# A change to a kernel

A Trainium2 kernel in raw Bass. Each change is traced through the code before it is run; then its result is given, and at the end why.

## The inputs

From the reference program:

~~~python
D_MODEL = 1024
BATCH = 1
SEQ = 256
DEPTH = 1
CHUNK = 64
N_MEM = 256
A_HEADS = 8
A_HEAD_DIM = 64
A_WIDTH = A_HEADS * A_HEAD_DIM
DECAY_LORA = 64
AAA_LORA = 64
GATE_LORA = 128
LNX_EPS = 64e-5
B_BLOCKS = 8
B_WIDTH = 512
B_BLOCK_DIM = B_WIDTH // B_BLOCKS
B_CONV = 4
LRU_C = 8.0
X_HEADS = 4
X_HEAD_DIM = D_MODEL // X_HEADS
D_FF = 2816
FFN_CONV = 3
NORM_EPS = 1e-6
RWKV_COLS = 3 * A_WIDTH + DECAY_LORA + AAA_LORA + GATE_LORA
P_IN = RWKV_COLS + 2 * B_WIDTH + 2 * D_MODEL
DEPTH_2 = 2
Q_BLOCK = 128
EPS = 1e-6
NEG_INF = -1e30
ROPE_THETA = 500000.0
RET_THETA = 10000.0
RET_HEADS = 4
RET_DK = 64
RET_DV = 128
MLA_HEADS = 8
MLA_Q_RANK = 256
MLA_KV_RANK = 128
MLA_NOPE = 64
MLA_ROPE = 32
MLA_DV = 64
DIFF_HEADS = 4
DIFF_HD = 64
DIFF_ROT = DIFF_HD // 4
N_BRANCH = 3
BRANCH_WIDTH = 512
CROSS_HEADS = 4
CROSS_HD = D_MODEL // CROSS_HEADS
IN_WIDTH = sum(IN_SPLITS)
_drawn_inputs = setup_inputs
def setup_inputs(seed=0):
    out = dict(first_inputs(seed))
    for name, value in second_inputs(seed + 1).items():
        if name != "x":
            out[name + "_2"] = value
    return out
def setup_inputs(seed=0):
    import zlib
    import numpy as np
    out = dict(_drawn_inputs(seed))
    spreads = {}
    factors = {'k_k': 7.45,
     'lnx_b': 3.18,
     'b_rg_a': 8.0,
     'b_rg_x': 8.0,
     'norm_x_g': 5.622,
     'norm_mem_g': 3.348,
     'ffn_conv_b': 2.949,
     'mla_q_norm_2': 8.0,
     'mla_kv_norm_2': 4.313,
     'diff_lambda_2': 5.016}
    for name, (base, spread) in spreads.items():
        noise = np.random.default_rng([zlib.crc32(name.encode()), seed]).standard_normal(out[name].shape)
        drawn = base * np.exp(spread * noise) if base else spread * noise
        out[name] = __import__('jax').numpy.asarray(drawn.astype(out[name].dtype))
    for name, factor in factors.items():
        out[name] = (out[name] * factor).astype(out[name].dtype)
    return out
~~~

## The kernel

This version passes the check below. Parts that the changes do not touch are left out, as marked.

~~~python
import math
from contextlib import ExitStack
import numpy as np
import concourse.bass as bass
from concourse import mybir
F32 = mybir.dt.float32
F32R = mybir.dt.float32r
I32 = mybir.dt.int32
ALU = mybir.AluOpType
ACT = mybir.ActivationFunctionType
AX = mybir.AxisListType
MUL, ADD, SUB, MAX, MIN = ALU.mult, ALU.add, ALU.subtract, ALU.max, ALU.min
T = 256
# ... lines 14 to 22 stand in the diff
PI = math.pi
class Count:
    def __init__(self, sem):
        self.sem, self.n, self.at, self.known = sem, 0, {}, False
    def done(self, *names):
        self.n += 1
        for name in names:
            self.at[name] = self.n
        return self.sem, 1
    def mark(self, *name):
        self.at[name] = self.n
    def now(self):
        return self.sem, self.n
    def after(self, *name):
        return self.sem, self.at[name] if self.known else 1
    def restart(self):
        self.n, self.known = 0, True
class Banks:
    def __init__(self, tensors):
        self.tensors, self.ended = tensors, {}
        self.restart()
    def restart(self):
        self.order, self.held, self.inside, self.bank, self.former = list(range(len(self.tensors))), set(), {}, {}, {}
    def take(self, *name, hold=False):
        b = next(b for b in self.order if b not in self.held)
        self.order.remove(b)
        self.order.append(b)
        self.former[name], self.inside[b], self.bank[name] = self.inside.get(b), name, b
        if hold:
            self.held.add(b)
        return self.tensors[b]
    def release(self, *name):
        b = self.bank[name]
        self.held.discard(b)
        self.order.remove(b)
        self.order.append(b)
    def of(self, *name):
        return self.tensors[self.bank[name]]
    def free(self, count, *name):
        self.ended.setdefault(name, {})[count] = count.now()
    def emptied(self, *name):
        return list(self.ended.get(self.former[name], {}).values())
class Nothing:
    def then_inc(self, sem, n):
        return self
    def wait_ge(self, sem, n):
        return self
    def matmul(self, *a, **k):
        return self
    def transpose(self, *a, **k):
        return self
    def activation(self, *a, **k):
        return self
    def tensor_tensor(self, *a, **k):
        return self
    def tensor_scalar(self, *a, **k):
        return self
    def scalar_tensor_tensor(self, *a, **k):
        return self
    def tensor_tensor_scan(self, *a, **k):
        return self
    def tensor_reduce(self, *a, **k):
        return self
    def tensor_copy(self, *a, **k):
        return self
    def reciprocal(self, *a, **k):
        return self
    def memset(self, *a, **k):
        return self
    def dma_start(self, *a, **k):
        return self
WIDE = ("b", 1)
W1_ORDER = (12, 13, 4, 5, 6, 7, 0, 1, 2, 3, 8, 9, 10, 11)
class Order:
    def __init__(self):
        self.steps, self.fill, self.aside, self.quiet, self.still = [], [], [], set(), False
    def put(self, *step):
        if self.still:
            self.quiet.add(len(self.steps))
        self.steps.append(step)
# ... lines 103 to 189 left out
def order():
# ... lines 191 to 194 left out
    def junction(p, s, fill=2):
# ... lines 196 to 208 left out
        if p not in ("mix", "c"):
# ... lines 210 to 212 left out
        if p in ("mix", "c"):
# ... lines 214 to 350 left out
    o.put("jn", "x0", 0)
    o.put("jn", "x0", 1)
    o.filler(4)
    for tb in range(2):
        o.put("jt", "x0", tb)
        o.put("jh", "x0", tb, 0)
        o.put("jh", "x0", tb, 1)
# ... lines 358 to 400 left out
    for k in range(4):
        o.work("out_row", "mix", k)
    cross("mix", "c", 2)
# ... lines 404 to 433 left out
    tile("py", 0)
    tile("py", 1)
    o.put("turned", 0)
    o.put("pairs", 0)
    tile("py", 2)
# ... lines 439 to 442 left out
    tile("py", 3)
# ... lines 444 to 588 left out
    for at, steps in enumerate(branches):
# ... lines 590 to 607 left out
def const_columns():
# ... lines 609 to 634 left out
    def rope(blocks, theta, dim):
        inv, sign = np.zeros((128, 1)), np.zeros((128, 1))
        f = (1.0 / (np.float32(theta) ** (np.arange(0, dim, 2, dtype=np.float32) / np.float32(dim)))).astype(np.float32)
        for at, half in blocks:
            for i in range(half):
                inv[at + i] = inv[at + half + i] = f[i]
                sign[at + i], sign[at + half + i] = -1.0, 1.0
# ... lines 642 to 654 left out
    at = np.arange(T) // 64
# ... lines 656 to 684 left out
NORM_ROWS = [(x, l) for l in range(2) for x in "amcb"]
POST_ROW = {s: i for i, s in enumerate(NORM_ROWS + ["f"])}
PRE_ROW = {s: 9 + i for i, s in enumerate(NORM_ROWS + ["x0", "c", "f"])}
FORMER = {("m", 0): ("a", 0), ("c", 0): ("m", 0), ("b", 0): ("c", 0), ("a", 1): ("b", 0),
          ("m", 1): ("a", 1), ("c", 1): ("m", 1), ("b", 1): ("c", 1), ("a", 0): "f", "f": "c", "c": "mix"}
def sums_of(i):
    return 0 if i < 2 else 2
def mem_of(i):
    if i < 2:
        return "memT", ("norm_mem_g", 0), ("w_ckv", 0)
    l = (i - 2) // 2
    return "mem2T", ("cross_norms_2", 24 * l + 16), ("cross_wkv_2", l)
def full(name, layer, k, n):
    return ((name, layer, 128 * k, 128, n, 128, 0, 0),)
def key_width(qb):
    return 128 if qb == 0 else 256
class Memory:
    def __init__(self, nc, ctx):
        def kept(name, shape, dt=F32):
            return ctx.enter_context(nc.sbuf_tensor(name, shape, dt))
        self.cst = kept("cst", [128, NCST])
        self.vec = kept("vec", [128, NV])
        self.rcol = kept("rcol", [128, 4])
        self.st = kept("st", [128, 32])
        self.scr, self.gb, self.stay = kept("scr", [128, 8]), kept("gb", [128, 24]), kept("stay", [128, 14])
        self.rch = kept("rch", [128, 8])
        pad = -((nc.sbuf_base + 31) // 32 * 32) % 512
        if pad:
            kept("pad", [128, pad // 4])
        self.raw = kept("raw", [128, RAW, UT * 128])
        self.whi = kept("whi", [128, SPL, UT * 128], F32R)
        self.wlo = kept("wlo", [128, SPL, UT * 128], F32R)
        self.X = kept("X", [128, 2, 1024])
        self.H_store = kept("H", [128, 8 * T + SLACK // 4], F32R)
        self.L_store = kept("L", [128, 8 * T + SLACK // 4], F32R)
        self.ps = [ctx.enter_context(nc.psum_tensor(f"ps{i}", [128, 512], F32)) for i in range(8)]
        low = (nc.sbuf_base + 511) // 512 * 512
        def at(name, kb, shape, dt=F32, lane=0):
            kb += sum(SLACK for start in SPREAD if kb >= start) / 1024
            off = low + (int(kb * 1024) + 63) // 64 * 64 + lane
            size = 4
            for d in shape[1:]:
                size *= d
            assert off + size <= nc.sbuf_top, (name, off + size, nc.sbuf_top)
            return nc.alloc_sbuf_tensor_at(name, shape, dt, offset=off)
        def two(name, kb, step, shape, dt=F32, lane=0):
            return [at(f"{name}{i}", kb + step * i, shape, dt, lane) for i in range(2)]
        full8, half, four = [128, 8, T], [128, 2, T], [128, 4, T]
        self.K, self.VV = at("K", 0, full8), at("VV", 8, [128, 2, 1024])
        self.mems = [[at("mem" + x, kb, full8), at("mh" + x, kb2, full8, F32R, lane), at("ml" + x, kb2 + 8, full8, F32R, lane)]
                     for x, kb, kb2, lane in (("a", 16, 24, SIDE), ("b", 98.6, 58.5, 0))]
        self.mems.append([self.mems[0][0], at("mhv", 24, full8, F32R), at("mlv", 32, full8, F32R)])
        self.smm, self.rbm = at("smm", 40, [128, T]), at("rbm", 41, [128, T])
        self.Yg, self.prow, self.Xn = at("Yg", 98.6, [128, 1024]), at("prow", 102.6, [128, 1024]), at("Xn", 106.6, [128, 2, 1024])
        self.row = at("row", 114.75, [128, 1024])
        self.HH_store, self.HL_store = (at(n, kb, [128, 22 * T + SLACK // 4], F32R) for n, kb in (("HH", 42.5), ("HL", 64.5)))
        self.GP = two("GP", 86.5, 2.04, [128, 2, T + 2])
        self.CV, self.UP = two("CV", 90.57, 2, half), two("UP", 94.57, 2, half)
        self.posi, self.posf, self.kf = at("posi", 98.6, [128, T], I32), at("posf", 99.6, [128, T]), at("kf", 100.6, [128, T])
        self.rope = [[at(f"cs{n}{x}", 119 + 2 * n + i, [128, T]) for i, x in enumerate("cs")] for n in range(3)]
        self.halves = [{n: at(n + str(h), 8 + 16 * h + 2 * i, half)
                        for i, n in enumerate(("R", "K2", "SG", "LC", "AA", "KN", "VF"))} for h in range(2)]
        self.MT = [two(f"MT{h}", 8 + 16 * h, 4, [128, 4, 4, 64]) for h in range(2)]
        self.AR = [at(f"AR{h}", kb, [128, 2, 2, 2, 128]) for h, kb in enumerate((82.1, 8))]
        self.TM = [at(f"TM{h}", kb, [128, 4, 2, 256]) for h, kb in enumerate((86.1, 12))]
        self.XT = [at(f"XT{h}", kb, [128, 8, 64]) for h, kb in enumerate((118.3, 20))]
        self.BT, self.KT = at("BT", 40, half), at("KT", 42, half)
        self.E1, self.E2, self.E3 = (at(f"E{i + 1}", 44 + 2 * i, half) for i in range(3))
        self.MO, self.YY, self.XX = two("MO", 50, 1, [128, 4, 64]), two("YY", 48, 1, [128, 4, 64]), at("XX", 44, [128, 8, 64])
        self.XAT, self.U, self.GV = at("XAT", 40, half), at("U", 42, [128, 2, 4, 64]), at("GV", 44, [128, 2, 4, 64])
        self.St = at("St", 46, [128, 2, 64])
        self.WC = two("WC", 52, 0.0625, [128, 2, 4])
        self.km, self.w8 = at("km", 52.25, [128, 4]), at("w8", 52.5, [128, 8, 4])
        self.msk = at("msk", 53, [128, NMSK - 1024])
        self.GG, self.BO, self.YA = two("GG", 58, 2, half, lane=SIDE - SLACK), two("BO", 62, 2, half, lane=SIDE - SLACK), two("YA", 66, 2, half)
        self.YH, self.YL = two("YH", 62, 2, half, F32R, SIDE - SLACK), two("YL", 58, 2, half, F32R, SIDE - SLACK)
        self.PX, self.PY = at("PX", 70, [128, 4, T + 3]), at("PY", 74.1, four)
        self.G1 = [at(f"GA{i}", 78.1 + 2 * i, half) for i in range(8)]
        self.RP = at("RP", 94.2, [128, 14, T + 1])
        self.WH, self.WL = at("WH", 108.3, half, F32R), at("WL", 110.3, half, F32R)
# ... lines 765 to 772 stand in the diff
                    "s4": two("s4c" + x, s4, 0.0625, [128, 8])}
        self.cross = [cross("a", 43, 60, 51, 59), cross("b", 50.5, 74.5, 98.6, 93)]
        self.QA, self.SQ, self.RQ, self.RV = at("QA", 42.5, four), at("SQ", 46.5, four), at("RQ", 50.5, four), at("RV", 54.5, [128, 2, 512])
        self.RG, self.DQ, self.DV = at("RG", 58.5, four), at("DQ", 62.5, full8), at("DV", 70.5, [128, 2, 512])
        self.MQ, self.MK, self.MV = at("MQ", 74.5, full8), at("MK", 82.5, full8), at("MV", 90.5, [128, 2, 512])
        self.swapped = {"rq": at("RS", 16, four), "qa": at("QS", 20, [128, 1, T]), "mq": at("MS", 24, full8), "dq": at("DS", 32, full8)}
        self.QH, self.QL = at("QH", 8, [128, 3, T], F32R, SIDE), at("QL", 11, [128, 3, T], F32R, SIDE)
        self.rbq, self.rbk = at("rbq", 14, [128, T], lane=SIDE), at("rbk", 15, [128, T], lane=SIDE)
        self.GT = [[at(f"GT{n}{i}", 16 + 8 * n + 2 * i, half) for i in range(4)] for n in range(3)]
        self.DT, self.PR = at("DT", 98.6, [128, 4, 384]), two("PR", 104.6, 1.5, [128, 384])
        self.OR, self.lam = at("OR", 107.6, four), at("lam", 111.65, [128, 8])
        self.s4 = [at(f"s4{i}", 111.75 + i * 0.0625, [128, 8]) for i in range(4)]
        self.E, self.EE, self.PT = two("E", 112, 2, [128, 2, 256]), two("EE", 42.5, 2, [128, 2, 256]), two("PT", 94.5, 2, [128, 2, 256])
        self.BRH = [at(f"BRH{n}", kb, four, F32R, SIDE) for n, kb in enumerate((50.5, 8, 74.5))]
        self.BRL = [at(f"BRL{n}", kb + 4, four, F32R, SIDE) for n, kb in enumerate((50.5, 8, 74.5))]
        self.MG = at("MG", 82.5, full8)
        self.masked = at("masked", 125, [128, 192], F32R)
        self.C, place = {}, 0
        for n in CONST_NAMES:
            self.C[n] = self.cst[:, place:place + CONST_W[n]]
            place += CONST_W[n]
    def high(self, s):
        return self.begun(self.H_store, 8, BEGIN[s][0])
    def low(self, s):
        return self.begun(self.L_store, 8, BEGIN[s][1])
    def hidden_high(self, s):
        return self.begun(self.HH_store, 22, HIDDEN[s][0])
    def hidden_low(self, s):
        return self.begun(self.HL_store, 22, HIDDEN[s][1])
    def begun(self, store, n, at):
        return store[:, at // 4:at // 4 + n * T].rearrange("p (k t) -> p k t", k=n)
    def mem(self, i):
        return self.mems[2 if i == 1 else int(i in (3, 5))]
    def att(self, s):
        return self.cross[s != "c"]
    def weights_of(self, n):
        return (self.E[0], self.EE[0], self.E[1], self.EE[1])[n % 4] if n < 8 else self.E[n % 2]
    def vc(self, name, i):
        a = VEC_AT[name][0] + i
        return self.vec[:, a:a + 1]
    def per(self, what, tb):
        return self.st[:, what + tb:what + tb + 1]
    def num(self, i):
        return self.C["num"][:, i:i + 1]
    def level(self, n):
        return self.msk[:, 256 + 64 * n:320 + 64 * n]
    def weight(self, i, n=1):
        s, c = (i // UT) % SPL, (i % UT) * 128
        return self.whi[:, s, c:c + 128 * n], self.wlo[:, s, c:c + 128 * n]
YA, YB, YR, YS, XA, XB, XR, XS = 0, 4, 6, 8, 12, 16, 18, 20
def pair(bank):
    return bank[:, :].rearrange("p (a n) -> p a n", a=2)
def four(bank):
    return bank[:, :].rearrange("p (a n) -> p a n", a=4)
def blocks(bank):
    return bank[:, 0:256].rearrange("p (a n) -> p a n", a=4)
def flat(ap):
    return ap.rearrange("p a n -> p (a n)")
def bc(ap, n, w=T):
    return ap.unsqueeze(1).broadcast_to([ap.shape[0], n, w])
def tensor_program(e, m, c, banks, plan, started):
    pe, act, dve, pool = c.pe, c.act, c.dve, c.pool
    C = m.C
    plan.clear()
    def bank_for(*name, hold=False):
        bank = banks.take(*name, hold=hold)
        for emptied in banks.emptied(*name):
            e.wait_ge(*emptied)
        return bank
    def tile(*spec):
        i = len(plan)
        plan.append(spec)
        if i % UT == 0:
            e.wait_ge(c.hi.sem, i // UT + 1)
            e.wait_ge(c.lo.sem, i // UT + 1)
        return i
    def blank(n):
        for _ in range(n):
            tile()
    def plain(o, l, r, *names, start=True, stop=True):
# ... lines 853 to 869 left out
    def half(stage, n, specs, hs, ls, ready=None, quarters=(0, 4)):
# ... lines 871 to 908 left out
    def outward(s):
        kind = s[0]
        if s == "mix":
            return 8, "w_mix_out", 0, m.high("mix"), m.low("mix"), lambda k: dve.after("gl", k // 2)
# ... lines 913 to 946 left out
        at = {}
# ... lines 948 to 981 left out
    def head(stage, part):
        name, s = stage[0], (("m", stage[1]) if stage[0] == "qa" else stage[1] if stage[1:] else "x0")
# ... lines 984 to 1053 left out
    def keys(i, n, *quarters):
        mem, mh, ml = m.mem(i)
        name, layer = mem_of(i)[2]
        half(("keys", i), n, [full(name, layer, k, 128 * n) for k in range(8)], parts(mh, 8), parts(ml, 8),
# ... lines 1058 to 1072 left out
    def w1(i):
        half(("w1",), i, [full("w_in", 0, k, 128 * W1_ORDER[i]) for k in range(8)], *split("x0"))
# ... lines 1075 to 1081 left out
    def lora_up(n):
        if n == 0:
            blank(4)
        name, rows, at, x = (("w_lora_up", 64, 0, 0), ("a_lora_up", 64, 64, 0), ("g_lora_up", 128, 0, 1))[n // 4]
        half(("lora_up",), n, [((name, 0, 0, rows, 128 * (n % 4), 128, at, 0),)], [m.WH[:, x, :]], [m.WL[:, x, :]],
             [dve.after("lora")])
    def in_tile(stage, base):
        def f(n):
            half((stage,), n, [full("w_in", 0, k, 128 * (base + n)) for k in range(8)], *split("x0"))
# ... lines 1091 to 1164 left out
    def solve(hf):
        TM, XT = m.TM[hf], m.XT[hf]
        two = [blocks(bank_for("xat", hf, par)) for par in range(2)]
        for g in range(2):
            e.wait_ge(*dve.after("xt", hf, 5, g))
        for h in range(4):
            i, hh = h // 2, h % 2
            for b in range(2):
                for par in range(2):
                    t = slice(64 * par, 64 * par + 64)
                    plain(two[par][64 * hh:64 * hh + 64, 2 * i + b, :], TM[t, 0, b, 64 * h:64 * h + 64], XT[t, 2 * h + b, :],
# ... lines 1176 to 1182 left out
    def chunk(hf, n):
# ... lines 1184 to 1186 left out
        if n:
            two = [bank_for("us", hf, n, hh) for hh in range(2)]
            e.wait_ge(*act.after("xat", hf))
            e.wait_ge(*dve.after("st", hf, n))
            for hh in range(2):
                rows = slice(64 * hh, 64 * hh + 64)
                for i in range(2):
                    plain(two[hh][rows_t, 64 * i:64 * i + 64], m.XAT[rows, i, 64 * n:64 * n + 64], St[rows, i, :],
# ... lines 1195 to 1227 left out
    def end(hf, p):
# ... lines 1229 to 1236 left out
        e.wait_ge(*(act.after("sq1", hf) if p == 1 else dve.after("rc8", hf)))
        for tb in range(2):
            t = slice(128 * tb, 128 * tb + 128)
            for q in range(2):
                at = 4 * tb + 2 * q
                if p == 1:
                    plain(bank[:, at:at + 2], m.sq1[:, q, t], C["bd"][:, 0:128:64], *[("end", hf, p)] * (tb == q == 1))
                else:
                    mm = e.transpose(pair(bank)[:, q, t], m.rx[:, 64 * at:64 * at + 128], C["ident"])
        if p == 2:
            mm.then_inc(*pe.done(("end", hf, p)))
    def branch_b(n):
        half(("branch_b",), n, [full("w_branch_b", 0, k, 128 * n) for k in range(4)], parts(m.BH, 4), parts(m.BL, 4),
             [dve.after("z")] * 4)
    def branch_a(n):
        half(("branch_a",), n, [full("w_branch_a", 0, k, 128 * n) for k in range(4)],
             [m.YH[k // 2][:, k % 2, :] for k in range(4)], [m.YL[k // 2][:, k % 2, :] for k in range(4)],
             [dve.after("yl", k // 2) for k in range(4)])
    def q(s, n):
        name, layer = ("w_cq", 0) if s == "c" else ("cross_wq_2", s[1])
        half(("q", s), n, [full(name, layer, k, 128 * n) for k in range(8)], *split(s))
# ... lines 1258 to 1289 left out
    def fin(s, n):
        half(("fin", s), n, [fin_spec(s, n, k) for k in range(8)], *split(s))
    def w2(name, base):
        def f(l, n):
            half((name, l), n, [full("w_in_2", l, k, base + 128 * n) for k in range(8)], *split(("m", l)))
# ... lines 1295 to 1305 left out
    def mq(l, n):
        half(("mq", l), n, [(("mla_wq_b_2", l, 128 * k, 128, 96 * n, 96, 0, 0),) for k in range(2)],
             [m.QH[:, k, :] for k in range(2)], [m.QL[:, k, :] for k in range(2)], [dve.after("ql", l, k) for k in range(2)])
    def mk(l, n):
        half(("mk", l), n, [(("mla_wkv_b_2", l, 0, 128, 128 * n, 64, 0, 0),)], [m.QH[:, 2, :]], [m.QL[:, 2, :]],
# ... lines 1311 to 1415 left out
    def branch(l, n, i):
        half(("branch", l, n), i, [(("w_branch_2", l, 512 * n + 128 * k, 128, 128 * i, 128, 0, 0),) for k in range(4)],
# ... lines 1418 to 1439 left out
def vector_program(e, m, c, banks, started):
# ... lines 1441 to 1547 left out
        at = slice(4 * j, 4 * j + 4), slice(128 * tb, 128 * tb + 128)
# ... lines 1549 to 1695 left out
    def end(hf, p):
        y, rc = m.YA[hf], m.rc8[hf][:, :]
# ... lines 1698 to 1701 left out
        elif p == 1:
            e.wait_ge(*act.after("rc8", hf))
            recip(rc, rc)
            own()
            copy(m.rx[:, :].rearrange("p (a n) -> p a n", a=8), rc.unsqueeze(2).broadcast_to([128, 8, 64]), ("rc8", hf))
# ... lines 1707 to 1793 left out
    def merge1(p):
        e.wait_ge(*act.after("gh", p))
        stt(m.low("mix")[:, 2 * p:2 * p + 2, :], m.G1[p][:, :, :], 0.5, m.high("mix")[:, 2 * p:2 * p + 2, :].bitcast(F32), MUL, SUB, ("gl", p))
# ... lines 1797 to 1932 left out
        at = 0 if name == "qa" else i
# ... lines 1934 to 2097 left out
def scalar_program(e, m, c, banks, started):
# ... lines 2099 to 2149 left out
    def root_of_row(sums, tb, col, half, o, *name, bias=0, mult=1.0):
        a = m.st[:, sums + 2 * tb + col:sums + 2 * tb + col + 1]
        own()
        if col == 0:
            do(m.per(half, tb), a, ACT.Identity, bias=m.num(bias), scale=mult / 1024)
        else:
            do(m.per(o, tb), a, ACT.Sqrt, name, bias=m.per(half, tb), scale=mult / 1024)
# ... lines 2157 to 2162 left out
    def jy(p, tb, col):
        if p in POST_ROW and p != "f":
            half = p[0] in ("a", "b")
            e.wait_ge(*pe.after("o", p, tb, col))
            squares(YA, tb, col, banks.of("o", p, tb, col)[:, :], ("ysq", p, tb, col))
            root_of_row(YA, tb, col, YB, YR, "yr", p, tb, bias=1 if half else 0, mult=4.0 if half else 1.0)
# ... lines 2169 to 2171 left out
    def jn(s, tb):
        if s == "x0":
# ... lines 2174 to 2284 left out
    def end(hf, p):
        if p == 0:
            e.wait_ge(*dve.after("centred", hf))
            do(m.sq1[:, :, :], m.YA[hf][:, :, :], ACT.Square, ("sq1", hf))
        elif p == 1:
            e.wait_ge(*pe.after("end", hf, 1))
            do(m.rc8[hf][:, :], banks.of("end", hf, 1)[:, 0:8], ACT.Sqrt, ("rc8", hf), bias=m.num(2), scale=1.0 / 64)
# ... lines 2292 to 2344 left out
    def merge1(p):
# ... lines 2346 to 2348 left out
        do(m.high("mix")[:, 2 * p:2 * p + 2, :], m.G1[p][:, :, :], ACT.Copy, ("gh", p), scale=0.5)
# ... lines 2350 to 2538 left out
def pool_program(e, m, c):
# ... lines 2540 to 2545 left out
    def zero():
        e.wait_ge(*dve.after("L", "x0", 1, 1))
# ... lines 2548 to 2587 left out
def sync_program(e, m, c, ins, out, started):
# ... lines 2589 to 2601 left out
    def first():
# ... lines 2603 to 2610 left out
        prow("x0")
# ... lines 2612 to 2641 left out
        for at, n in TURNED[name]:
# ... lines 2643 to 2655 left out
    def prow(s):
        if s == "c":
            e.wait_ge(*dve.after("z"))
        elif s != "x0":
# ... lines 2660 to 2777 left out
~~~

## The check

Each version is built for the chip and then run in the instruction-level simulator with its race detector on. The run must end, and the outputs must be finite and agree with the reference within bounds. A version can fail by a data race, a semaphore race, a deadlock, NaN or inf, wrong values, a read of memory that it has not written, or a refusal by the build. The simulator fills memory that was never written with NaN and refuses most reads of bytes that still belong to an earlier tile.

## Change 1, to the kernel above

~~~diff
--- before.py
+++ after.py
@@ -14,9 +14,9 @@
 UT = 8
 RAW = 5
 SPL = 4
-SLACK, SIDE = 256, 64
+SLACK, SIDE = 256, 192
 SPREAD = (16, 40, 58, 82.5)
-BEGIN = {"x0": (64, 64), "mix": (0, 0), "c": (64, 64), "f": (64, 64), ("a", 0): (64, 64), ("m", 0): (64, 64), ("o", 0): (0, 0), ("c", 0): (64, 64), ("b", 0): (64, 64), ("a", 1): (64, 64), ("m", 1): (64, 64), ("o", 1): (0, 0), ("c", 1): (64, 64), ("b", 1): (64, 64)}
+BEGIN = {"x0": (192, 192), "mix": (0, 0), "c": (192, 192), "f": (192, 192), ("a", 0): (192, 192), ("m", 0): (192, 192), ("o", 0): (0, 0), ("c", 0): (192, 192), ("b", 0): (192, 192), ("a", 1): (192, 192), ("m", 1): (192, 192), ("o", 1): (0, 0), ("c", 1): (192, 192), ("b", 1): (192, 192)}
 HIDDEN = {"f": (0, 0), ("a", 0): (0, 0), ("b", 0): (0, 0), ("a", 1): (0, 0), ("b", 1): (0, 0)}
 NU = 635
 C_W = math.exp(-0.5)
@@ -765,8 +765,8 @@
         self.sqw, self.scan, self.sqx = at("sqw", 112.3, four), at("scan", 116.3, [128, 512]), at("sqx", 118.3, four)
         self.XB, self.Ag, self.Xg, self.TH = (at(n, 94.2 + 4 * i, four) for i, n in enumerate(("XB", "Ag", "Xg", "TH")))
         self.BH, self.BL = at("BH", 110.25, four, F32R, SIDE), at("BL", 114.25, four, F32R, SIDE)
-        self.sq1, self.rc8 = at("sq1", 118.3, half), two("rc8", 52.75, 0.0625, [128, 8])
-        self.rx = at("rx", 120.3, [128, 512])
+        self.sq1, self.rc8 = at("sq1", 118.5, half), two("rc8", 52.75, 0.0625, [128, 8])
+        self.rx = at("rx", 120.5, [128, 512])
         def cross(x, q, oh, e, s4):
             return {"Q": at("Q" + x, q, full8), "OH": at("OH" + x, oh, full8, F32R), "OL": at("OL" + x, oh + 8, full8, F32R),
                     "E": two("Ec" + x, e, 2, [128, 2, 256]), "PT": two("PTc" + x, e + 4, 2, [128, 2, 256]),
~~~

### Trace

1. Hunks, in order. (a) `SIDE` 64→192, with `SLACK` still 256; it moves every tile placed with `lane=SIDE` or `SIDE - SLACK`: mha/mla, GG, BO, YH, YL, BH, BL, QH, QL, rbq, rbk, BRH, BRL. (b) Every nonzero `BEGIN` goes 64→192, shifting views of `H_store` and `L_store`. (c) `sq1` 118.3→118.5, `rx` 120.3→120.5. No semaphore, wait, bank or shape changes.

2. Do the BEGIN views stay inside their stores? A store holds `8 * T + SLACK // 4` = 2112 floats, or 8448 bytes. `begun` slices from 192//4 = 48 to 48+2048 = 2096. That is inside, and the start is a multiple of 4 bytes.

3. Do shifted views meet different blocks of the "mix" view at 0? Block k of "c" was 1024k+64..1024k+1088 and becomes 1024k+192..1024k+1216. Both straddle mix blocks k and k+1. By 128-token halves: tb 0 was 64..576 and becomes 192..704, inside block k; tb 1 was 576..1088 and becomes 704..1216, in k and k+1. For k = 3 and k = 7 the pattern is the same, with block 7's tail in the slack. Mix pair p (2048p..2048p+2048) still meets x0 blocks 2p-1, 2p, 2p+1. The same block pairs conflict as before, so waits naming those blocks cover the same sets.

4. Low lane tiles, offsets relative to `low`. `at` adds 256 for each SPREAD start passed. QH is 8K+192, QL 11K+192, rbq 14K+192, and rbk ends 16K+192; 16K tiles begin at 16K+256. BRH1/BRL1 also end at 16K+192. mha is 24K+448 and mla 32K+448..40K+448; the 40K tiles begin at 40K+512. mema ends 24K+256. No new neighbour.

5. Negative lanes: 192-256 = -64. GG is 58K+768-64 = 58K+704 and two of them end at 62K+704, where BO0 and YH0 begin. BO1 ends 66K+704; YA0 starts 66K+768. YL and YH coincide with GG and BO as before. Gap of 64 bytes, closed.

6. BRH0 is 50.5K+704, BRL0 ends 58.5K+704, and RG begins at 58.5K+768. BRH2 is 74.5K+960, BRL2 ends 82.5K+960, and MG/MK begin at 82.5K+1024. These close too.

7. BH/BL at the top: the spread is 1024. TH ends at 109824+4096 = 113920; BH starts 112896+1216 = 114112. BL starts 118208 and ends 122304. Old BL ended 122176, exactly where a tile at 118.3 starts (121139+1024, rounded up to 122176). New `sq1` starts 122368, 64 past BL, and ends 124416; new `rx` starts 124416 and ends 126464. Those two are clear of BL and of each other.

8. Does moving sq1 or rx reach a new tile? In kb without spread, rx runs 120.5..122.5 (was to about 122.3), inside the rope tile at 122..123 it already overlapped. sq1 at 118.5..120.5 still meets the rope tiles at 119 and 120, `row` to 118.75, XT0 and sqx. No new partner; `masked` at 125 remains the top.

9. Not moved: `sqx` and `XT0` at 118.3, both starting 122176. BL now covers their first 128 bytes, tail of BL block 3. Are they live with BL? `sqx` is allocated with `sqw` (112.3) and `scan` (116.3), both of which already lie over BH/BL, so that group appears to belong to a phase before BL. XT0 is read by `solve(0)`, with writes marked `("xt", hf, 5, g)`.

10. Is XT0 finished before BL is first written? `("turned", 0)` and `("pairs", 0)` sit among the "py" tiles. Branch B's XB/Ag/Xg/TH lie over RP, the source projections, so they should follow both halves' preparation. sq1 of `end(0, 0)` already overlies XT0, which dies before half 0's end. The steps fixing BL's first write against `solve(0)` are left out; nothing printed shows them overlapping.

11. Operand checks: shifts are multiples of 64 bytes, and element alignment (the Trainium skill's SBUF page) holds. Partition starts are unchanged, so no engine rule changes.

12. Forecast: every printed neighbour sum closes, and the two tiles that BL would newly hit while live with it were moved. The riskiest new overlap is BL's last 128 bytes on XT0/sqx; sqx's group reuse of BH/BL space and XT0's early use point to separate lifetimes. A pass is likelier, with a race there as the alternative.

Verdict before the run: it passes the check (chance of passing: 73 in 100).

### Result

The version passed the check. It also gave the right result on a Trainium2 chip.

## Why change 1 passed

A near version read memory that it had not written, or went out of bounds:

~~~text
RuntimeError: Attempt to read data for sbuf tensor BL_156 (id: 128) accessed memory that's potentially conflicting with
  - sq1_157 (line 729, 
~~~

From that version to this one:

~~~diff
--- before.py
+++ after.py
@@ -766,6 +766,6 @@
         self.XB, self.Ag, self.Xg, self.TH = (at(n, 94.2 + 4 * i, four) for i, n in enumerate(("XB", "Ag", "Xg", "TH")))
         self.BH, self.BL = at("BH", 110.25, four, F32R, SIDE), at("BL", 114.25, four, F32R, SIDE)
-        self.sq1, self.rc8 = at("sq1", 118.3, half), two("rc8", 52.75, 0.0625, [128, 8])
-        self.rx = at("rx", 120.3, [128, 512])
+        self.sq1, self.rc8 = at("sq1", 118.5, half), two("rc8", 52.75, 0.0625, [128, 8])
+        self.rx = at("rx", 120.5, [128, 512])
         def cross(x, q, oh, e, s4):
             return {"Q": at("Q" + x, q, full8), "OH": at("OH" + x, oh, full8, F32R), "OL": at("OL" + x, oh + 8, full8, F32R),
~~~

The tightest place is the end of `BL`, placed by `at("BL", 114.25, four, F32R, SIDE)`. Counting from `low`, with four SPREAD slacks (1024 bytes), it started at 118016 + 64 and ended at 122176. The old `sq1` at 118.3 also starts at 122176 after rounding up to 64, so the two were flush in the kernel before the change.

With SIDE at 192, `BL` runs from 118208 to 122304, which is 128 bytes into the old `sq1`. `at("sq1", 118.5, half)` starts at 122368 and leaves 64 bytes free. It then ends at 124416, beyond the old `rx` start of 124224, so `at("rx", 120.5, [128, 512])` moves `rx` to 124416, flush again.

The near version differs only in these two placement lines. Its message names the pair: a read of `BL_156` meets bytes that `sq1_157` also claims. `branch_b` reads `parts(m.BL, 4)` on the tensor engine, while `end` writes `sq1` with `ACT.Square`. The rule comes from code and message: tiles in use together may not share bytes, and the byte arithmetic comes from `at`. Moving `rx` without `sq1`, or the reverse, was not run. The run on the chip gave the right result.

The trace in hindsight. The forecast was right. Step 7 decided it: its bounds 122304, 122368, 124416 and 126464 recount correctly, and the near run confirms the `BL` and `sq1` conflict it avoids.

Step 12 is false in "the two tiles that BL would newly hit while live with it were moved". `BL` ends at 122304 and the old `rx` starts at 124224, so `BL` would newly hit only `sq1` of those two; `rx` moved because the new `sq1` ends at 124416.

Steps 9 and 10 rested on left-out ordering lines: that `sqx` and `XT0` are finished before `BL` is written was inferred. The pass settles for this build that the 128 bytes `BL` newly shares with them do no harm there.

To carry over. When a shared lane offset such as `SIDE` grows, recompute in bytes the end of each tile placed with it and compare it with the rounded start of the next tile in use at the same time; then recheck the neighbour of each tile moved to make room.
